# A change to a kernel

A Trainium2 kernel in Tile. Each change is traced through the code before it is run; then its result is given, and at the end why.

## The reference

~~~python
import math
import jax, jax.numpy as jnp
from jax import lax
import numpy as np
D_MODEL = 1024
BATCH = 1
SEQ = 4096
DEPTH = 1
D_MIX = D_MODEL
D_ATTN = D_MIX // 2
D_POOL = D_MIX - D_ATTN
HEAD_DIM = 64
N_Q_HEADS = D_ATTN // HEAD_DIM
N_KV_HEADS = 2
Q_PER_KV = N_Q_HEADS // N_KV_HEADS
D_KV = N_KV_HEADS * HEAD_DIM
WINDOW = 128
BLOCK = 128
N_BUCKETS = 32
MAX_DISTANCE = 128
POOL_WINDOWS = (2, 4, 8, 16)
N_POOL_GROUPS = len(POOL_WINDOWS)
POOL_GROUP = D_POOL // N_POOL_GROUPS
D_IN = 2 * D_ATTN + 2 * D_KV + 2 * D_POOL
EPS = 1e-6
NEG = -1e30
kernel_name = "hymba_bidir_swa_pool_hybrid"
def rmsnorm(x, g):
    xf = x.astype(jnp.float32)
    y = xf * lax.rsqrt(jnp.mean(xf * xf, axis=-1, keepdims=True) + EPS)
    return (y * g.astype(jnp.float32)).astype(x.dtype)
def t5_bucket(rel):
    nb = N_BUCKETS // 2
    max_exact = nb // 2
    ret = jnp.where(rel > 0, nb, 0)
    n = jnp.abs(rel)
    nf = jnp.maximum(n, 1).astype(jnp.float32)
    large = max_exact + (jnp.log(nf / max_exact) / math.log(MAX_DISTANCE / max_exact)
                         * (nb - max_exact)).astype(jnp.int32)
    large = jnp.minimum(large, nb - 1)
    return ret + jnp.where(n < max_exact, n, large)
def banded_attention(q, k, v, rel_bias, sink):
    B, S = q.shape[0], q.shape[1]
    nb = S // BLOCK
    qb = q.reshape(B, nb, BLOCK, N_KV_HEADS, Q_PER_KV, HEAD_DIM)
    pad = ((0, 0), (BLOCK, BLOCK), (0, 0), (0, 0))
    kp = jnp.pad(k, pad).reshape(B, nb + 2, BLOCK, N_KV_HEADS, HEAD_DIM)
    vp = jnp.pad(v, pad).reshape(B, nb + 2, BLOCK, N_KV_HEADS, HEAD_DIM)
    kw = jnp.concatenate([kp[:, :-2], kp[:, 1:-1], kp[:, 2:]], axis=2)
    vw = jnp.concatenate([vp[:, :-2], vp[:, 1:-1], vp[:, 2:]], axis=2)
    scale = HEAD_DIM ** -0.5
    s = jnp.einsum('bnqkgd,bnskd->bnkgqs', qb, kw).astype(jnp.float32) * scale
    qi = jnp.arange(BLOCK)[:, None]
    kj = jnp.arange(3 * BLOCK)[None, :]
    rel = (kj - BLOCK) - qi
    bias = rel_bias.astype(jnp.float32)[t5_bucket(rel)]
    bias = jnp.transpose(bias, (2, 0, 1)).reshape(N_KV_HEADS, Q_PER_KV, BLOCK, 3 * BLOCK)
    key_pos = jnp.arange(nb)[:, None] * BLOCK - BLOCK + jnp.arange(3 * BLOCK)[None, :]
    valid = (jnp.abs(rel) <= WINDOW)[None] & ((key_pos >= 0) & (key_pos < S))[:, None, :]
    s = jnp.where(valid[None, :, None, None], s + bias[None, None], NEG)
    sk = sink.astype(jnp.float32).reshape(1, 1, N_KV_HEADS, Q_PER_KV, 1, 1)
    m = jnp.maximum(jnp.max(s, axis=-1, keepdims=True), sk)
    p = jnp.exp(s - m)
    p = p / (jnp.sum(p, axis=-1, keepdims=True) + jnp.exp(sk - m))
    o = jnp.einsum('bnkgqs,bnskd->bnqkgd', p.astype(v.dtype), vw)
    return o.reshape(B, S, N_Q_HEADS * HEAD_DIM)
def multiscale_pool(u, pool_w, pool_scale):
    B, S, _ = u.shape
    uf = u.astype(jnp.float32)
    c = jnp.concatenate([jnp.zeros((B, 1, D_POOL), jnp.float32), jnp.cumsum(uf, axis=1)], axis=1)
    t = jnp.arange(S)
    outs = []
    for gi, w in enumerate(POOL_WINDOWS):
        left = w // 2
        right = w - 1 - left
        lo = jnp.maximum(t - left, 0)
        hi = jnp.minimum(t + right + 1, S)
        sl = slice(gi * POOL_GROUP, (gi + 1) * POOL_GROUP)
        cg = c[..., sl]
        mean = (cg[:, hi] - cg[:, lo]) / (hi - lo).astype(jnp.float32)[None, :, None]
        outs.append(mean - uf[..., sl])
    y = jnp.stack(outs, axis=2)
    y = jnp.einsum('bsgc,gcd->bsgd', y, pool_w.astype(jnp.float32)).reshape(B, S, D_POOL)
    return (y * pool_scale.astype(jnp.float32)).astype(u.dtype)
def setup_inputs(seed: int = 0) -> dict:
    key = jax.random.key(seed)
    ks = jax.random.split(key, 10)
    f32 = jnp.float32
    x = jax.random.normal(ks[0], (BATCH, SEQ, D_MODEL), f32)
    pre_norm_g = 1.0 + 0.05 * jax.random.normal(ks[1], (DEPTH, D_MODEL), f32)
    w_in = jax.random.normal(ks[2], (DEPTH, D_MODEL, D_IN), f32) * D_MODEL ** -0.5
    rel_bias = 0.5 * jax.random.normal(ks[3], (N_BUCKETS, N_Q_HEADS), f32)
    attn_sink = 0.5 * jax.random.normal(ks[4], (DEPTH, N_Q_HEADS), f32)
    pool_w = jax.random.normal(ks[5], (DEPTH, N_POOL_GROUPS, POOL_GROUP, POOL_GROUP), f32) * POOL_GROUP ** -0.5
    pool_scale = 1.0 + 0.1 * jax.random.normal(ks[6], (DEPTH, D_POOL), f32)
    w_out = jax.random.normal(ks[7], (DEPTH, D_MIX, D_MODEL), f32) * D_MIX ** -0.5
    post_norm_g = 1.0 + 0.05 * jax.random.normal(ks[8], (DEPTH, D_MODEL), f32)
    return {"x": x, "pre_norm_g": pre_norm_g, "w_in": w_in, "rel_bias": rel_bias,
            "attn_sink": attn_sink, "pool_w": pool_w, "pool_scale": pool_scale,
            "w_out": w_out, "post_norm_g": post_norm_g}
def reference(x, pre_norm_g, w_in, rel_bias, attn_sink, pool_w, pool_scale, w_out, post_norm_g):
    B, S, _ = x.shape
    splits = [D_ATTN, D_ATTN + D_KV, D_ATTN + 2 * D_KV,
              2 * D_ATTN + 2 * D_KV, 2 * D_ATTN + 2 * D_KV + D_POOL]
    for l in range(DEPTH):
        h = rmsnorm(x, pre_norm_g[l])
        proj = jnp.einsum('bsd,de->bse', h, w_in[l])
        q, k, v, g_a, u_p, g_p = jnp.split(proj, splits, axis=-1)
        q = q.reshape(B, S, N_Q_HEADS, HEAD_DIM)
        k = k.reshape(B, S, N_KV_HEADS, HEAD_DIM)
        v = v.reshape(B, S, N_KV_HEADS, HEAD_DIM)
        a = banded_attention(q, k, v, rel_bias, attn_sink[l]) * jax.nn.silu(g_a)
        p = multiscale_pool(u_p, pool_w[l], pool_scale[l]) * jax.nn.silu(g_p)
        mixed = jnp.einsum('bse,ed->bsd', jnp.concatenate([a, p], axis=-1), w_out[l])
        x = x + rmsnorm(mixed, post_norm_g[l])
    return x
_drawn_inputs = setup_inputs
def setup_inputs(seed=0):
    import zlib
    import numpy as np
    out = dict(_drawn_inputs(seed))
    spreads = {}
    factors = {'attn_sink': 8.0}
    for name, (base, spread) in spreads.items():
        noise = np.random.default_rng([zlib.crc32(name.encode()), seed]).standard_normal(out[name].shape)
        drawn = base * np.exp(spread * noise) if base else spread * noise
        out[name] = __import__('jax').numpy.asarray(drawn.astype(out[name].dtype))
    for name, factor in factors.items():
        out[name] = (out[name] * factor).astype(out[name].dtype)
    return out
~~~

## The kernel

This version passes the check below. Parts that the changes do not touch are left out, as marked.

~~~python
from contextlib import ExitStack
import numpy as np
import concourse.bass as bass
import concourse.tile as tile
from concourse import mybir
from concourse._compat import with_exitstack
F32 = mybir.dt.float32
F16 = mybir.dt.float16
BF16 = mybir.dt.bfloat16
I32 = mybir.dt.int32
AF = mybir.ActivationFunctionType
ALU = mybir.AluOpType
PSUM = bass.MemoryType.PSUM
DRAM = bass.MemoryType.DRAM
P = 128
S = 4096
D = 1024
KT = D // P
# ... lines 19 to 38 left out
O11, O12, O21, O22, OT1, OT2, OT4, OT3 = range(8)
HK = KT // 2
# ... lines 41 to 51 left out
def hybrid_layer(ctx: ExitStack, tc, io, out):
# ... lines 53 to 56 left out
    dram = ctx.enter_context(tc.tile_pool(name="dram", bufs=1, space=DRAM))
    gemm = ctx.enter_context(tc.tile_pool(name="gemm", bufs=1, space=PSUM))
    banks = [0]
    def bank(name):
        banks[0] += 1
        return gemm.tile([P, T], F32, name=name, tag=f"acc{banks[0] % 3}")
    g_pre = const.tile([P, KT], F32, name="g_pre")
    nc.sync.dma_start(g_pre, io["g_pre"])
    mhalf = const.tile([P, 1], F32, name="mhalf")
    nc.vector.memset(mhalf, -0.5)
    raw = const.tile([P, W_BUFS, D], F32, name="raw")
    yflat = const.tile([P, NH * BW + D], F32, name="ybig")
    ybig = yflat[:, : 4 * D].rearrange("p (s d) -> p s d", s=4)
    xt = const.tile([P, 3, 2, 2, HK, HALF], F16, name="xt")
    raw16 = raw.rearrange("p s d -> p (s d)").bitcast(F16)
    wa = const.tile([P, 3, 2, 7 * HK, HALF], F16, name="wa")
    wa_rows = wa.rearrange("p q a (s k) c -> p (q a) s (k c)", s=7)
    wb_h = raw16[:, : 6 * D].rearrange("p (j k c) -> p j k c", j=6, k=KT)
    wb_l = raw16[:, 6 * D :].rearrange("p (j k c) -> p j k c", j=6, k=KT)
    wkv = raw16[:, : 7 * D].rearrange("p (s a k c) -> p s a k c", s=7, a=2, k=HK)
    wq_a = raw16[:, 7 * D : 11 * D].rearrange("p (s a j k c) -> p s a j k c", s=2, a=2, j=2, k=HK)
    kk = [raw.rearrange("p s d -> p (s d)")[:, 22 * UT + UT * i : 23 * UT + UT * i] for i in range(2)]
    bias = yflat[:, : NH * BW].rearrange("p (h k) -> p h k", h=NH)
    gpost = yflat[:, NH * BW :]
    sc = const.tile([P, 18], F32, name="sc")
    isc = const.tile([P, 18], F32, name="isc")
    cg = const.tile([P, 8], F32, name="cg")
    usc = const.tile([P, 4], F32, name="usc")
    cga = const.tile([P, 2], F32, name="cga")
    invc = const.tile([P, NH], F32, name="invc")
    negc = const.tile([P, NH], F32, name="negc")
    nsink = const.tile([P, NH], F32, name="nsink")
    rowsc = const.tile([P, KT], F32, name="rowsc")
# ... lines 90 to 95 stand in the diff
    rs_scr = dram.tile([NM, T], F32, name="rs_scr")
    yp_scr = dram.tile([NB, P, 4, P], F32, name="yp_scr")
    ga_scr = dram.tile([NB, P, 4, P], F32, name="ga_scr")
    w_scr = dram.tile([8, P, 2, HK, 512], F16, name="w_scr")
# ... lines 100 to 105 stand in the diff
        m3 = comm.tile([P, 1], F32, name="m3", tag="m3")
        nc.vector.tensor_scalar(
            out=m3, in0=m2, scalar1=floor, scalar2=2.0 / (top * top), op0=ALU.max, op1=ALU.mult
        )
        m4 = comm.tile([P, 1], F32, name="m4", tag="m4")
        nc.vector.tensor_scalar(
            out=m4.bitcast(I32), in0=m3.bitcast(I32), scalar1=24, scalar2=127,
            op0=ALU.logical_shift_right, op1=ALU.bitwise_xor,
        )
        nc.vector.tensor_scalar(
            out=m4.bitcast(I32), in0=m4.bitcast(I32), scalar1=23, scalar2=None,
            op0=ALU.logical_shift_left,
        )
        n = dst.shape[1]
        nc.vector.tensor_scalar(
            out=dst, in0=m4 if n == 1 else m4.to_broadcast([P, n]), scalar1=2.0**63, scalar2=None,
            op0=ALU.mult,
        )
    with ExitStack() as actx:
        pa = actx.enter_context(tc.tile_pool(name="pa", bufs=2))
        pa1 = actx.enter_context(tc.tile_pool(name="pa1", bufs=1))
        psa = actx.enter_context(tc.tile_pool(name="psa", bufs=2, space=PSUM))
        ones16 = pa1.tile([P, P], BF16, name="ones16")
        nc.vector.memset(ones16, 1.0)
        ones32 = pa1.tile([P, P], F32, name="ones32")
        nc.vector.memset(ones32, 1.0)
        cbig = pa1.tile([P, 8, T], F32, name="cbig")
        edge = pa1.tile([P, 4, 16], F32, name="edge")
        pw = pa1.tile([P, 4, P], F32, name="pw")
        wsq = pa1.tile([P, 18], F32, name="wsq")
        osq = pa1.tile([P, KT], F32, name="osq")
        raw_free, c_free = list(range(W_BUFS)), list(range(8))
# ... lines 138 to 142 left out
        def due(t, fn, *args):
            plan.append((t, len(plan), fn, args))
# ... lines 145 to 149 left out
        def x_square(b, eng=None, src=None):
# ... lines 151 to 156 left out
            if eng is None:
                nc.scalar.activation(junk, src, AF.Square, scale=X_SQ, accum_out=acc)
            else:
                eng.tensor_tensor_reduce(
                    out=junk, in0=src, in1=src, scale=X_SQ**2, scalar=0.0,
# ... lines 162 to 171 left out
        def x_pair(b):
            return (
                cbig[:, 2 * b : 2 * b + 2].rearrange("p a d -> p (a d)").bitcast(F16)
                .rearrange("p (s a d) -> p s a d", s=2, a=2)
            )
        def x_high(b):
            nc.scalar.activation(
                x_pair(b)[:, :, 0], ybig[:, b].rearrange("p (s d) -> p s d", s=2), AF.Copy,
                scale=rs_t[0][:, 1, b : b + 1],
# ... lines 181 to 200 left out
        PLACE = {
            "A11": ("X", 0, Y11), "A12": ("X", 1, Y12), "A21": ("W", 0, Y21), "A22": ("W", 1, Y22),
            "S2": ("Y", 0, Y11), "S1": ("Y", 1, Y22), "S4": ("Z", 0, Y12), "S3": ("Z", 1, Y21),
# ... lines 204 to 240 left out
        def x_sum(name, eng=nc.vector):
            o, a, b, op = {
                "S1": (Y22, Y21, Y22, ALU.add), "S3": (Y21, Y11, Y21, ALU.subtract),
                "S2": (Y11, Y22, Y11, ALU.subtract), "S4": (Y12, Y12, Y11, ALU.subtract),
# ... lines 245 to 258 left out
        gb = g_pre.rearrange("p (k o) -> p k o", o=1).to_broadcast([P, KT, P])
# ... lines 260 to 278 left out
        def raw_load(key, src):
            if raw_free:
                nc.sync.dma_start(raw_get(key), src)
            else:
                raw_wait.append((key, src))
# ... lines 284 to 288 left out
        def gain_square():
            nc.vector.tensor_tensor(out=gg, in0=gb, in1=gb, op=ALU.mult)
        def w_fold(si):
            nc.vector.tensor_tensor(out=raw_k(si), in0=raw_k(si), in1=gb, op=ALU.mult)
        def w_fold_act(si, part):
            for k in range(4 * part, 4 * part + 4):
                nc.scalar.activation(
                    raw_k(si)[:, k], raw_k(si)[:, k], AF.Copy, scale=g_pre[:, k : k + 1]
# ... lines 297 to 308 left out
        def u_fold(j, half):
# ... lines 310 to 312 left out
            nc.vector.tensor_tensor(
                out=raw_k(A_U + j)[:, ks, :], in0=w_t.pop(("up", j, half)), in1=gb[:, ks, :],
# ... lines 315 to 322 left out
        def w_norm_raw(si, of):
            first = of not in n2_t
            if first:
                n2_t[of] = psa.tile([P, 2, P], F32, name=f"n2_{of}", tag="n2")
            sq = sq_t.pop(si)
            for k in range(KT):
                nc.tensor.matmul(
                    n2_t[of][:, 0 if first else 1], gg[:, k, :], sq[:, k, :],
                    start=(k == 0 and first), stop=(k == KT - 1), skip_group_check=True,
# ... lines 332 to 379 left out
        def w_high(si):
            nc.scalar.activation(w_place(si, 0), raw_k(si), AF.Copy, scale=sc[:, si : si + 1])
# ... lines 382 to 387 left out
        def t_sums(s1, eng=nc.vector):
# ... lines 389 to 406 left out
        def t_high(s1, i):
            nc.scalar.activation(
                t_place(s1, i, 0), t_src(s1, i), AF.Copy, scale=sc[:, s1 : s1 + 1]
            )
        def t_low(s1, i):
# ... lines 412 to 417 left out
            elif i > 1:
                c_free.append(tt_t[s1][i - 2])
        def wb_load():
# ... lines 421 to 438 left out
        def q_get(key):
            s = raw_get(key).bitcast(F16).rearrange("p (a d) -> p a d", a=2)
# ... lines 441 to 444 left out
        def q_high(c, g):
            s = q_get(("qo", c, g))
            s1 = pair_of(c)[0]
            nc.scalar.activation(s[:, 0], q_src(c, g), AF.Copy, scale=sc[:, s1 : s1 + 1])
# ... lines 449 to 457 left out
        def q_store(c, g):
            s = w_t.pop(("qo", c, g, "o"))
            for i, slot in enumerate(((0, 1), (2, 3), (7, 6), (5, 4))[g]):
                dst = kv_scr[slot] if c == KV else wq_scr[slot, :, :, c]
# ... lines 462 to 559 left out
        def out_square(k):
            junk = pa.tile([P, D], BF16, name=f"oj{k}", tag="sq")
            nc.scalar.activation(
                junk, raw_of(("o", k)), AF.Square, scale=rowsc[:, k : k + 1],
# ... lines 564 to 580 left out
        def wo_scale(kk):
            w = raw_of(("w", kk))
            nc.scalar.activation(w, w, AF.Copy, scale=rowsc[:, kk : kk + 1])
# ... lines 584 to 590 left out
        def wo_sum1(k):
# ... lines 592 to 595 left out
        def wo_sum2(k):
# ... lines 597 to 599 left out
        def wo_src(k, o):
            return {O11: ("w", k), O21: ("w", HK + k), OT1: ("t", k), OT4: ("w", k)}[o]
        def wo_pair(o):
            return raw_of(("p", o)).bitcast(F16).rearrange("p (a d) -> p a d", a=2)
# ... lines 604 to 606 left out
        def wo_low(k, o):
# ... lines 608 to 611 left out
            if o == OT4:
                for key in (("w", k), ("w", HK + k), ("t", k)):
                    raw_put(key)
        def wo_store(k, o):
            for i in range(2):
                nc.sync.dma_start(
                    w_scr[o + i, :, :, k, :], wo_pair(o)[:, :, i * 512 : i * 512 + 512]
# ... lines 619 to 644 left out
        def silu(si):
            nc.scalar.activation(
                plain_dest(si), acc_t.pop((0, si)), AF.Silu, scale=cg[:, si : si + 1]
# ... lines 648 to 724 left out
        def weight(si, a, k, slot=None):
# ... lines 726 to 770 left out
        STEPS = (
            ("A11", 0, "p1"), ("A12", 1, "c11"), ("S2", 4, "u2"), ("S1", 2, "u4"),
# ... lines 773 to 775 left out
        def product(m, op, q):
            name, slot, what = STEPS[op]
# ... lines 778 to 790 left out
            for k in range(HK):
                for wi, xi in ((0, 0), (1, 0), (0, 1)):
                    for c in range(2):
                        nc.tensor.matmul(
                            acc[:, c], wa[:, q, wi, slot * HK + k, c * P : (c + 1) * P], x[:, xi, k, :],
# ... lines 796 to 811 left out
        def join(m, q, b, part, n, h):
# ... lines 813 to 816 left out
            if q == QU:
                c_free.append(c_t.pop((m, q, part)))
        def silus(m, q, n, h, src):
            for i in range(2):
                si = 4 * q + 2 * n + i
                nc.scalar.activation(
                    dest(m, q, n, h)[:, i], src[:, i], AF.Silu, scale=cg[:, si : si + 1]
                )
        def gates(m, q, part, n, h):
            silus(m, q, n, h, cbig[:, c_t[m, q, part]].rearrange("p (c t) -> p c t", c=2))
            c_free.append(c_t.pop((m, q, part)))
# ... lines 828 to 900 left out
        for b, (s, c, h, l) in enumerate(
# ... lines 902 to 938 left out
        def pair_split(s1, t):
# ... lines 940 to 942 left out
            for i, si in enumerate((s1, s1 + 2)):
# ... lines 944 to 1020 left out
        def x_loads(m, *ts):
            for i, (a, b) in enumerate(ts):
# ... lines 1023 to 1031 left out
        cast(1, "A11", t1 - 6.0)
        cast(1, "A12", t1 - 4.7)
# ... lines 1034 to 1037 left out
        for i, name in enumerate(("S1", "S3", "S2", "S4")):
            due(t1 + 4.0 + 1.25 * i, x_sum, name)
        cast(1, "S2", t1 + 9.0)
        cast(1, "S1", t1 + 10.2)
# ... lines 1042 to 1051 left out
        def macro_x(m, t, op, s21, s4, s3, ys):
            cast(m, "S4", s4)
            cast(m, "S3", s3)
            if m > 1:
                cast(m, "S2", t + 8.7)
                cast(m, "S1", t + 9.7)
# ... lines 1058 to 1063 left out
            for y, d in zip((0, 3, 1, 2), ys):
                due(d, y_scale, m + 1, y)
            cast(m + 1, "A11", op(4) + 0.8)
            cast(m + 1, "A12", op(4) + 3.9)
# ... lines 1068 to 1071 left out
            for i, name in enumerate(("S1", "S3", "S2", "S4")):
# ... lines 1073 to 1076 left out
                due(t + spread, rs_spread, m)
        T0 = [0.0, t1] + [t1 + 21.0 + 14 * PT + MACRO * i for i in range(NM - 1)]
        def at_(m, t, fn, *args):
            due(T0[m] + t, fn, *args)
        def kv_level():
            k, v = SB + B_K, SB + B_V
            lev = n2_t["lev"] = comm.tile([P, 1], F32, name="lev", tag="lev")
            nc.vector.tensor_tensor(
                out=lev, in0=sc[:, v : v + 1], in1=isc[:, k : k + 1], op=ALU.mult
            )
        def kv_even():
            w = raw_of(SB + B_V)
            nc.scalar.activation(w, w, AF.Copy, scale=n2_t.pop("lev"))
        def kv_pair():
            k, v = SB + B_K, SB + B_V
            at_(1, 15.0, w_load, v, io["w_b"][B_V])
            at_(1, 27.0, w_fold_act, v, 0)
            at_(1, 29.6, w_fold_act, v, 1)
            at_(5, 2.0, w_load, k, io["w_b"][B_K])
            at_(5, 29.0, w_load, v, io["w_b"][B_V])
            for t, si, part in ((9.5, k, 0), (12.1, k, 1), (35.6, v, 0), (38.2, v, 1)):
                at_(5, t, w_fold_act, si, part)
            for si, m, t, n in ((v, 1, 37.9, 39.5), (k, 5, 20.0, 23.4)):
                at_(m, t, w_square, si)
                at_(m, n, w_norm, si)
                at_(m, n + 0.5, w_scale, si)
                at_(m, n + 1.2, w_scaled, si)
            at_(1, 41.0, raw_put, v)
            at_(5, 25.0, kv_level)
            at_(5, 41.0, kv_even)
            at_(6, 2.0, q_sums, KV)
            for g, (mm, h) in enumerate(((5, 43.3), (5, 49.3), (6, 5.4), (6, 8.0))):
# ... lines 1109 to 1125 stand in the diff
            s1, s2 = Q1 + c, Q1 + c + 2
            at_(m, d - 9.0, w_load, s1, io["w_b"][B_Q + c])
            at_(m, d - 8.9, w_load, s2, io["w_b"][B_Q + c + 2])
            for t, si, part in ((3.4, s1, 0), (6.0, s1, 1), (8.6, s2, 0), (11.2, s2, 1)):
                at_(m, d + t, w_fold_act, si, part)
            at_(m, d + 15.0, w_square, s1)
            at_(m, d + 17.0, w_square, s2)
            at_(m, d + 23.0, pair_norm, s1)
            at_(m, d + 23.5, pair_scale, s1)
            at_(m, d + 24.2, pair_scaled, s1)
            at_(*sums, q_sums, c)
            for g, (mm, h) in enumerate(parts):
                at_(mm, h, q_high, c, g)
                at_(mm, h + 1.2, q_low, c, g)
                at_(mm, h + 3.2, q_store, c, g)
        kv_pair()
        q_pair(0, 2, 0.0, (3, 2.0), (2, 24.4), (2, 27.0), (3, 5.4), (3, 6.6))
        q_pair(1, 3, 5.0, (4, 1.5), (3, 29.4), (3, 32.0), (4, 4.2), (4, 5.4))
        at_(1, 30.0, small_loads)
        at_(1, 41.0, gate_scale)
        at_(1, 41.4, out_scales)
        for k, (m, a, b) in enumerate((
            (1, 46.0, 59.0), (1, 58.0, 71.0), (1, 70.0, 77.5), (2, 20.5, 33.3), (2, 34.0, 46.4),
            (3, 1.2, 12.2), (3, 19.0, 30.0), (3, 21.0, 34.5),
        )):
            at_(m, a, out_load, k)
            at_(m, b, out_square, k)
        at_(3, 39.5, out_norm)
# ... lines 1154 to 1162 stand in the diff
        at_(7, 20.6, gain_load)
        at_(7, 34.0, load_x_first, 0)
        at_(7, 49.0, load_x_first, 1)
        for m in range(1, NM):
            at_(m, 13.0, y_store, m, 0)
            at_(m, 38.0 if m == 1 else 30.0, y_store, m, 1)
        for h in range(NH):
            at_(7, 28.0 + 1.2 * h, bias_head, h)
        at_(7, 37.0, bias_sinks)
        for m in range(1, NM):
            t0 = T0[m]
            if m == 1:
                quads, z = (QU, QP), t0 + 21.0
            else:
                quads, z = (QU, QP, QG), t0
            step = len(quads) * PT
            def op_at(i, z=z, step=step):
                return z + i * step
            if m == 1:
                macro_x(
                    1, t0, op_at, t0 + 15.0, op_at(2) + 0.3, op_at(2) + 1.5,
                    (t0 + 34.0, t0 + 35.2, t0 + 41.0, t0 + 43.6),
                )
                x_ahead(3, t0 + 10.0)
            else:
                macro_x(
                    m, t0, op_at, t0 + 11.5, t0 + 17.2, t0 + 19.1,
                    (t0 + 21.0, t0 + 22.2, t0 + 28.5, t0 + 29.7),
                )
                x_ahead(m + 2, t0)
            for i in range(7):
                for c, q in enumerate(quads):
                    t = op_at(i) + c * PT
                    due(t, product, m, i, q)
                    after(m, i, q, t + PT + 0.1)
        with tc.manual_schedule(engines={E.PE, E.DVE, E.Activation, E.Pool, E.SP}):
            for t, n, fn, args in sorted(plan, key=lambda s: s[:2]):
                fn(*args)
    pb = ctx.enter_context(tc.tile_pool(name="pb", bufs=2, reuse_waits="tile"))
# ... lines 1202 to 1235 stand in the diff
            return FIRST[name].rearrange("p a (k t) -> p a k t", k=HK)
        s = (7 * (m - 1) + QUADS.index(name)) % 4
        return xt[:, 1 + s // 2, s % 2]
    def x_half(u):
        return xt[:, 1 + ru(u)]
    def x_spare(u):
        return xt[:, 2 - u].rearrange("p s a k t -> p (s a) k t")
    def load_x(m, *names):
        for name in names if m < NM else ():
            src = {
                "A11": lambda: x_scr[2 * m][:, 0], "A12": lambda: x_scr[2 * m][:, 1],
                "A22": lambda: x_scr[2 * m + 1][:, 1],
                "S2": lambda: y_scr[m, 0][:, 0], "S1": lambda: y_scr[m, 0][:, 1],
                "S4": lambda: y_scr[m, 1][:, 0], "S3": lambda: y_scr[m, 1][:, 1],
            }[name]()
            nc.sync.dma_start(x_quad(m, name), src)
    wq_m = [
        xt[:, 0, i].rearrange("p a k t -> p (a k t)").rearrange(
            "p (a j k c) -> p a j k c", a=2, j=2, k=HK
        ) for i in range(2)
    ]
    def wq(slot):
        if slot < 2:
            return wq_a[:, slot]
        return wq_m[slot - 2] if slot < 4 else wq_b[slot - 4]
    def load_wq(i, slot):
        nc.sync.dma_start(
            wq(slot).rearrange("p a j k c -> p a (j k c)"),
            wq_scr[i].rearrange("p a j d -> p a (j d)"),
        )
    def load_kv():
# ... lines 1267 to 1288 left out
    def due(t, fn, *args):
        plan.append((t, len(plan), fn, args))
# ... lines 1291 to 1300 left out
    def scores(b, half):
        u, tl = b // 2, rb(b) % 2 * P
        kbs = keys(b)
        first = (rb(b) - 1 + kbs[0]) * P
# ... lines 1305 to 1309 left out
        for jj in range(2):
            for n, (qi, ki) in enumerate(((0, 0), (1, 0), (0, 1))):
                for r0, nr, lo, hi in parts:
                    k0 = first % RK + lo
# ... lines 1314 to 1321 left out
    def logits(b, half, i):
# ... lines 1323 to 1330 left out
        nc.vector.tensor_tensor_reduce(
            out=p_t[b, half][:, hh, :nk], in0=s_t[b, half][jj][:, gg, :nk],
            in1=bias[:, h, lo : lo + nk], scale=negc[:, h : h + 1], scalar=nsink[:, h : h + 1],
            op0=ALU.add, op1=ALU.min, accum_out=nm_t[b, half][:, hh : hh + 1],
        )
    def exps(b, half, i):
# ... lines 1337 to 1340 left out
        nc.scalar.activation(
            p[:, hh, :nk], p[:, hh, :nk], AF.Exp, bias=nm_t[b, half][:, hh : hh + 1],
            scale=-1.0, accum_out=den_t[b, half][:, hh : hh + 1],
# ... lines 1344 to 1370 left out
    def probs(b, half, i):
        nk = len(keys(b)) * P
        if i == ORDER[0]:
            pn_t[b, half] = pb.tile(
                [P, 2 * 4 * 3 * P], F16, name=f"pn{b}_{half}", tag="pn", bufs=PN_BUFS
            )
        nc.scalar.activation(
            prob_view(b, half)[:, 0, i], p_t[b, half][:, i, :nk], AF.Copy,
            scale=rd_t[b, half][:, 0, i : i + 1],
# ... lines 1380 to 1387 left out
    pt_all = wa_rows[:, 3:6, 4:7].rearrange("p w s (n q) -> p w (s n) q", q=P)
# ... lines 1389 to 1397 left out
    def softmax(b, half, t):
        starts.append(t)
# ... lines 1400 to 1416 left out
    def settled(entries):
# ... lines 1418 to 1427 left out
        for t, n, fn, args in sorted(entries, key=lambda s: s[:2]):
            if fn in on_dve + on_act + others:
# ... lines 1430 to 1444 left out
                for i, s in enumerate(starts):
                    for j, (a, b, c, most) in enumerate(spans):
# ... lines 1447 to 1467 left out
                if fn in (mean, rescale, add_x, store_sum):
# ... lines 1469 to 1476 left out
                    done.append((t, n, fn, args))
# ... lines 1478 to 1489 left out
            done.append((t, n, fn, args))
# ... lines 1491 to 1520 left out
    def v_tile(u):
        v_t[u] = pb.tile([P, 2, 2, P], F16, name=f"vv{u}", tag="v", bufs=3)
# ... lines 1523 to 1528 left out
    KV_STEPS = {
        "p1": ("A11", 0), "p2": ("A12", 1), "p6": ("S2", 4), "p5": ("S1", 2),
# ... lines 1531 to 1533 left out
    def kv_product(m, what, bank, onto=None):
        name, slot = KV_STEPS[what]
# ... lines 1536 to 1541 left out
        for k in range(HK):
            for wi, xi in ((0, 0), (1, 0), (0, 1)):
                nc.tensor.matmul(
                    acc, wkv[:, slot, wi, k, :], x[:, xi, k, :],
# ... lines 1546 to 1574 left out
    def high_v(u, m, src):
        v = vt_t[u] = pb.tile([P, 2, UT], F16, name=f"vt{u}", tag="vt", bufs=1)
# ... lines 1577 to 1591 left out
    def q_terms(acc, x, slot, first, last):
        w, n = wq(slot), 0
        for k in range(HK):
            for wi, xi in ((0, 0), (1, 0), (0, 1)):
                for jj in range(2):
                    nc.tensor.matmul(
                        acc[:, jj], w[:, wi, jj, k, :], x[:, xi, k, :],
                        start=(first and n == 0), stop=(last and n > 3 * 2 * HK - 3),
# ... lines 1600 to 1606 left out
    def q_tile(u, half):
        q_t[u, half] = pb.tile([P, 2, 2, UT], F16, name=f"q{u}_{half}", tag=f"q{half}", bufs=1)
        return q_t[u, half]
    def keep_q(u, half, key):
        split_h(q_tile(u, half)[:, 0], kv_t[key])
    def rest_q(u, half, key):
        q = q_t[u, half]
        split_l(q[:, 0], q[:, 1], kv_t.pop(key))
    def keep_kq(u, half, m, i):
        nc.scalar.copy(q_tile(u, half)[:, 0], kq[m, i])
    def rest_kq(u, half, m, i, eng=nc.gpsimd):
        q = q_t[u, half]
        eng.tensor_tensor(out=q[:, 1], in0=kq.pop((m, i)), in1=q[:, 0], op=ALU.subtract)
    kq = {}
    def q_product(m, what, bank, onto=None):
        name, slot = KV_STEPS[what]
        acc = q_acc((m, what), bank) if onto is None else kv_t[m, onto]
        q_terms(acc, x_quad(m, name), slot, onto is None, True)
    def q_keep(m):
        kq[m, 1] = pb.tile([P, 2, UT], F32, name=f"kq1_{m}", tag="kq1", bufs=1)
        nc.scalar.mul(kq[m, 1], kv_t[m, "p1"], QKV_EVAC)
    def q_join(m, what, i, o):
        if o == 2 and what == "p5":
            kq[m, 2] = pb.tile([P, 2, UT], F32, name=f"kq2_{m}", tag="kq2", bufs=1)
        nc.vector.scalar_tensor_tensor(
            out=kq[m, o], in0=kv_t[m, what], scalar=QKV_EVAC, in1=kq[m, i], op0=ALU.mult,
            op1=ALU.add,
        )
    def q_join3(m):
        acc = kv_t[m, "p3"]
        nc.vector.scalar_tensor_tensor(
            out=acc, in0=kq[m, 2], scalar=1.0 / QKV_EVAC, in1=acc, op0=ALU.mult, op1=ALU.add
# ... lines 1639 to 1645 stand in the diff
        p_ps = gemm.tile([P, 512], F32, name=f"ob{b}", tag=f"acc{bank}")
        o_lo = o_ps.rearrange("p h q -> p (h q)")[:, : 4 * QH].rearrange("p (h q) -> p h q", q=QH)
        o_hi = p_ps[:, : 4 * QH].rearrange("p (h q) -> p h q", q=QH)
        s0, s1 = sorted(s01 := [slot_t[b, half] for half in range(2)])
        o_t[b] = o_lo, o_hi, s01 != [s0, s1]
        p = pt_all[:, s0 : s1 + 1 : s1 - s0].rearrange(
            "p s (v g j k) q -> p v g s j k q", v=2, g=2, j=2
        )
        terms = ((0, 0), (1, 0), (0, 1))
        lo, hi, whole = slice(0, QH), slice(QH, P), slice(0, P)
        groups = (
            [(0, n, kb, whole) for n in range(3) for kb in (0, 1)]
            + [(1, n, kb, whole) for n in range(3) for kb in (1, 2)],
            [c for n in range(3) for c in ((0, n, 2, lo), (1, n, 0, hi))],
        )
        begun = set()
        for part, cuts in enumerate(groups):
            for m, (side, n, kb, rows) in enumerate(cuts):
                ku, kt = divmod(rb(b) - 1 + kb, 2)
                vi, pi = terms[n]
                for g in range(2):
                    a = slice(64 * g, 64 * g + 64)
                    nc.tensor.matmul(
                        (o_lo, o_hi)[side][a], v_t[ru(ku)][rows, vi, kt, a],
                        p[rows, pi, g, :, :, kb, (lo, hi)[side]],
                        start=(side, g) not in begun, stop=(part == 1 and m >= len(cuts) - 2),
                        skip_group_check=True,
                    )
                    begun.add((side, g))
    def values(b, bank=None):
        pt_free.extend(slot_t[b, half] for half in range(2))
# ... lines 1677 to 1681 left out
        for half in range(2):
            n = 0
            for i, kb in enumerate(kbs):
# ... lines 1685 to 1694 left out
    def gated(b, o, hi, ho, qs):
        nc.vector.scalar_tensor_tensor(
            out=at[b][:, ho, qs], in0=o[:, hi], scalar=cga[:, 0:1], in1=ga_t[b][:, ho, qs],
            op0=ALU.mult, op1=ALU.mult,
        )
    def gate_side(b, side):
# ... lines 1701 to 1706 left out
        for hi, ho in zip(*hs):
# ... lines 1708 to 1718 left out
    def high(u, name, f):
        if u:
            tag = {"12": "s1"}.get(name, name)
            y = pb.tile([P, 4, 2, P], F16, name=f"y{name}_{u}", tag=f"y{tag}", bufs=1)
# ... lines 1723 to 1747 left out
        yf[u, 2] = pb.tile([P, 4, P], F32, name=f"s1_{u}", tag="s1", bufs=1)
# ... lines 1749 to 1755 left out
    def sums(u, t, d=0.0):
# ... lines 1757 to 1759 left out
        pair(t + 1.4, u, "s2", a11)
# ... lines 1761 to 1766 left out
    def last_product(i, name, o, c, first):
        if first:
# ... lines 1769 to 1775 left out
        for k in range(HK):
            for yi, wi in ((0, 0), (0, 1), (1, 0)):
                nc.tensor.matmul(
                    last_z[i, c], y[:, k, yi, :], wo[o][:, wi, k // 2, k % 2, :],
                    start=(first and n == 0), stop=(not first and n == 3 * HK - 1),
# ... lines 1781 to 1788 left out
    def last_square(i, c):
        junk = pb.tile([P, 512], BF16, name=f"jkz{i}{c}", tag="junk", bufs=1)
        nc.scalar.activation(
            junk, last_z[i, c], AF.Square, scale=2.0**-5,
            accum_out=ss_t[0][:, 2 * i + c : 2 * i + c + 1],
        )
    def product(u, name, o, tag, acc=None):
# ... lines 1796 to 1799 left out
        for k in range(HK):
            for yi, wi in ((0, 0), (0, 1), (1, 0)):
                nc.tensor.matmul(
                    z_t[u, tag], y[:, k, yi, :], wo[o][:, wi, k // 2, k % 2, :],
# ... lines 1804 to 1818 left out
    def open_second(u):
        mo_t[u].append(pb.tile([P, D], F32, name=f"mo{u}_1", tag="mo1", bufs=1))
    def square(u, i, c, bank=None):
        junk = pb.tile([P, 512], BF16, name=f"jkb{u}_{i}{c}", tag="junk", bufs=1)
        src = mo_t[u][i][:, (LO, HI)[c]] if bank is None else z_t[u, bank]
        nc.scalar.activation(
            junk, src, AF.Square, scale=2.0**-5, accum_out=ss_t[u][:, 2 * i + c : 2 * i + c + 1]
# ... lines 1826 to 1832 left out
        eng.tensor_tensor(out=mo, in0=mo, in1=gpost[:, cs], op=ALU.mult)
    def add(u, dst, src, bank):
        (i, c), (k, e) = dst, src
        mo = mo_t[u]
        nc.vector.tensor_tensor(out=mo[i][:, c], in0=z_t[u, bank], in1=mo[k][:, e], op=ALU.add)
    def load_xr(u, i):
        b = 2 * u + 1 - i
        xr_t[b] = spare32(wb_h, b - 1) if b else spare32(wb_l, 0)
        nc.sync.dma_start(xr_t[b], io["x"][rb(b) * P : (rb(b) + 1) * P, :])
    def mean(u, i):
        ss = ss_t[u]
        ms = pb.tile([P, 1], F32, name=f"ms{u}_{i}", tag="ms")
        nc.vector.tensor_scalar(
            out=ms, in0=ss[:, 2 * i : 2 * i + 1], scalar1=ss[:, 2 * i + 1 : 2 * i + 2],
            scalar2=epss, op0=ALU.add, op1=ALU.add,
        )
        rs_t[u, i] = pb.tile([P, 1], F32, name=f"rs{u}_{i}", tag="rs")
        nc.gpsimd.tensor_tensor(out=rs_t[u, i], in0=ms, in1=mhalf, op=ALU.pow)
    def residual(u, i, cs):
        xr = xr_t[2 * u + 1 - i][:, cs]
        nc.vector.scalar_tensor_tensor(
            out=xr, in0=mo_t[u][i][:, cs], scalar=rs_t[u, i], in1=xr, op0=ALU.mult, op1=ALU.add
        )
    def rescale(u, i):
        mo = mo_t[u][i]
        nc.scalar.activation(mo, mo, AF.Copy, scale=rs_t[u, i])
    def add_x(u, i):
        b = rb(2 * u + 1 - i)
        nc.gpsimd.dma_start(mo_t[u][i], io["x"][b * P : (b + 1) * P, :], accum_op=ALU.add)
    def store_sum(u, i):
        b = rb(2 * u + 1 - i)
        nc.sync.dma_start(out[b * P : (b + 1) * P, :], mo_t[u][i])
# ... lines 1865 to 1872 stand in the diff
        due(now[0], fn, *args)
        now[0] += us
        return now[0]
    free = [0.0, 0.0]
    def visit(b, half):
        now[0] = max(now[0], free[0])
        t = max(pe(1.1, scores, b, half), free[1])
        softmax(b, half, t)
        free[:] = t + 2.9, t + 7.9
    def do_kv(u, i=2, late=0.0, k_high=0.0, k_low=0.5):
        pe(2.6, proj_k, u, i)
        t = pe(2.8, proj_v, u)
        due(t - 2.8 + late + k_high, keep_k, u)
        due(t - 2.8 + late + k_low, rest_k, u)
        due(t - 2.8 + late + k_low + 2.0, again_k, u)
        due(t + late, keep_v, u)
        due(t + 0.5 + late, rest_v, u)
    def do_q(u, half, i):
        t = pe(5.3, proj_q, u, half, i)
        due(t, keep_q, u, half, (u, half))
        due(t + 0.6, rest_q, u, half, (u, half))
    def attend(b, bank=None):
        t = pe(2.1 if bank is None else 1.8, values, b, bank)
        if bank is not None:
            due(t, gate_side, b, 1)
        due(t, gate, b)
        if b % 2:
            pair(t + 0.8, b // 2, "11", a11)
        else:
            sums(b // 2, t + 3.9)
    M, MK = 2.6, 1.3
    def mix_p1(u, f):
        due(pe(M, product, u, "11", O11, f), begin, u, f)
    def mix_p4(u, f):
        pe(M, product, u, "22", OT4, f)
    def mix_p2(u, f):
        t = pe(M, product, u, "12", O21, f, True)
        due(t, square, u, 0, 0, f)
        due(t + 0.1, gain11, u, f)
    def mix_p6(u, f):
        due(pe(M, product, u, "s2", OT2, f), add, u, (0, HI), (0, HI), f)
    def mix_p7(u, f, f4):
        t = pe(M, product, u, "s3", OT3, f)
        due(t - 0.1, open_second, u)
        due(t, add, u, (1, HI), (0, HI), f)
        due(t + 0.1, add, u, (1, LO), (1, HI), f4)
        due(t + 1.4, square, u, 1, 0)
        due(t + 2.0, gain, u, 1, LO)
    def mix_p5(u, f):
        t = pe(M, product, u, "s1", OT1, f)
        due(t, add, u, (1, HI), (1, HI), f)
        due(t + 0.7, square, u, 1, 1)
        due(t + 1.4, gain, u, 1, HI)
        finish(u, 1, t + 4.0)
    def mix_p3(u, f):
        t = pe(M, product, u, "s4", O22, f, True)
        due(t, add, u, (0, HI), (0, HI), f)
        due(t + 0.7, square, u, 0, 1)
        due(t + 1.4, gain, u, 0, HI)
        finish(u, 0, t + 4.0)
    def finish(u, i, t):
        due(t, mean, u, i)
        due(t + 2.2, rescale, u, i)
        due(t + 3.4, add_x, u, i)
        due(t + 8.0, store_sum, u, i)
    def turn_22(u, t):
        pair(t, u, "22", a22)
    def turn_12(u, t):
        pair(t, u, "12", a12)
    def quads_in(u, t):
        due(t, pool_in, u, 0)
        due(t + 10.0, pool_in, u, 1)
    u = NU - 1
    due(0.1, pool_in, u, 0)
    due(0.1, pool_in, u, 1)
# ... lines 1948 to 1957 stand in the diff
    def k_first(m, bank="o"):
        due(pe(MK, kv_product, m, "p1", bank), kv_keep, m)
    def k_second(m, bank="o"):
        w = NU - 1 - 2 * m
        t = pe(MK, kv_product, m, "p2", bank, "p1")
        due(t, high_k, w, m, "p1")
        due(t + 0.5, low_k, w, m, "p1")
        due(t + 2.5, again_k, w)
    def k_sum(m, what, bank, o):
        due(pe(MK, kv_product, m, what, bank), kv_join, m, what, 1, o)
    def v_first(m, bank):
        w = NU - 1 - 2 * m
        t = pe(MK, kv_product, m, "p3", bank)
        due(t, kv_join3, m)
        due(t + 0.5, high_v, w, m, "p3")
        due(t + 1.0, low_v, w, m, "p3")
        due(t + 1.8, turn_v, w)
    def v_second(m, bank):
        w = NU - 2 - 2 * m
        t = pe(MK, kv_product, m, "p7", bank)
        due(t, kv_join, m, "p7", 2, 2)
        due(t + 0.5, high_v, w, m, None)
        due(t + 1.1, rest_vv, w)
        due(t + 2.2, turn_v, w)
    def k_third(m, bank):
        w = NU - 2 - 2 * m
        t = pe(MK, kv_product, m, "p4", bank, "p7")
        due(t, kv_join, m, "p7", 1, 1)
        due(t + 0.5, high_k, w, m, None)
        due(t + 1.1, rest_kk, w)
    def q_first(m, bank):
# ... lines 1989 to 2015 left out
    due(now[0], load_x, 2, "A11")
    due(now[0] + 0.1, load_wq, 7, 2)
    q_sum(1, "p6", 2, 1)
    for m in range(1, NM):
# ... lines 2020 to 2040 left out
        else:
            due(now[0], load_wo, O22)
            pe(M, q_product, m, "p2", b1, "p1")
            due(now[0] + 2.0, load_wo, OT1)
# ... lines 2045 to 2052 left out
        if m > 1:
# ... lines 2054 to 2056 left out
            due(now[0], load_x, m + 1, "A11")
# ... lines 2058 to 2074 left out
        due(now[0], load_x, m + 1, "A12")
# ... lines 2076 to 2088 left out
        due(t, load_x, m + 1, "S2")
# ... lines 2090 to 2098 left out
        due(t, load_x, m + 1, "S1")
# ... lines 2100 to 2114 left out
    def at_(t, fn, *args):
        due(z + t, fn, *args)
# ... lines 2117 to 2132 left out
    def ending(u, i, tm, tr, split=False):
# ... lines 2134 to 2139 left out
        for n, cs in enumerate((LO, HI) if split else (slice(0, D),)):
            at_(tr + 0.7 * n, residual, u, i, cs)
            at_(tr + 1.3 + 0.7 * n, store, u, i, cs)
    at_(0.0, product, 2, "s3", OT3, 0)
    at_(2.6, open_second, 2)
    at_(2.6, product, 2, "s1", OT1, 1)
    at_(5.2, scores, 1, 0)
    at_(6.3, product, 1, "11", O11, 0)
    at_(8.9, product, 2, "s4", O22, 1, True)
    at_(11.5, values, 2)
    at_(13.6, scores, 1, 1)
    at_(14.7, product, 1, "22", OT4, 2)
    at_(17.3, product, 1, "12", O21, 0, True)
    at_(19.9, scores, 0, 0)
    at_(20.8, product, 1, "s2", OT2, 1)
    at_(23.4, product, 1, "s3", OT3, 0)
    at_(26.0, scores, 0, 1)
    at_(26.9, product, 1, "s1", OT1, 1)
    at_(29.5, values, 1)
    at_(31.6, product, 1, "s4", O22, 1, True)
    at_(34.2, last_product, 1, "22", O21, 0, True)
    at_(36.8, last_product, 1, "22", O22, 1, True)
    at_(39.4, last_product, 0, "12", O21, 0, True)
    at_(42.0, last_product, 0, "12", O22, 1, True)
    at_(44.6, values, 0)
    at_(45.9, last_product, 0, "11", O11, 0, False)
    at_(48.5, last_product, 0, "11", O12, 1, False)
    at_(51.1, last_product, 1, "21", O11, 0, False)
    at_(53.7, last_product, 1, "21", O12, 1, False)
# ... lines 2169 to 2192 left out
    cast(18.4, 18.6, 1, "s2", a11, V)
# ... lines 2194 to 2230 left out
    at_(17.4, load_wo, O12)
# ... lines 2232 to 2247 left out
def _edge_table():
    t = np.concatenate([np.arange(8), np.arange(S - 8, S)])
    rows = []
    for w in (2, 4, 8, 16):
        left, right = w // 2, w - 1 - w // 2
        rows.append(w / (np.minimum(t + right + 1, S) - np.maximum(t - left, 0)))
    return np.asarray(rows, np.float32)
def kernel(x, pre_norm_g, w_in, rel_bias, attn_sink, pool_w, pool_scale, w_out, post_norm_g):
# ... lines 2256 to 2259 left out
    wo = np.asarray(w_out).reshape(D, D)
# ... lines 2261 to 2264 left out
    wo_a = wo[:512].reshape(2, 4, 64, D).transpose(1, 0, 2, 3).reshape(512, D)
    key = np.arange(3 * P)[None, :] - P - np.arange(P)[:, None]
    arrays = {
# ... lines 2268 to 2277 left out
        "w_out": np.concatenate([wo_a, wo[512:]], axis=0).reshape(KT, P, D),
# ... lines 2279 to 2293 left out
~~~

## The check

Each version is built for the chip and then run in the instruction-level simulator with its race detector on. The run must end, and the outputs must be finite and agree with the reference within bounds. A version can fail by a data race, a semaphore race, a deadlock, NaN or inf, wrong values, a read of memory that it has not written, or a refusal by the build. The simulator fills memory that was never written with NaN and refuses most reads of bytes that still belong to an earlier tile. Tile gives a tile its slot at its first write; tiles of one tag take their slots in the order in which the code first writes them, while other ready work may be reordered; a deadlock over slots is found when the kernel is built.

## Change 1, to the kernel above

~~~diff
--- before.py
+++ after.py
@@ -90,6 +90,24 @@
     sigma = const.tile([P, 1], F32, name="sigma")
     epss = const.tile([P, 1], F32, name="epss")
     psc = const.tile([P, 4], F32, name="psc")
+    def wo_place(slot):
+        return wa_rows[:, 0:4, slot].rearrange("p (w h) (k c) -> p w h k c", w=2, k=2)
+    def wo_line(row):
+        return wa_rows[:, row, 0:4].rearrange("p (w h) (k c) -> p w h k c", w=2, k=2)
+    wo = {
+        O11: wo_place(0), O21: wo_place(1), OT4: wo_place(2), OT3: wo_place(3), OT2: wo_line(4),
+        OT1: wo_line(5), O22: wa_rows[:, 0:2, 4:6].rearrange("p w h (k c) -> p w h k c", k=2),
+    }
+    wo[O12] = wo[OT4]
+    wq_b = [
+        wa_rows[:, 0:2, 6].rearrange("p a (j k c) -> p a j k c", j=2, k=HK),
+        wa_rows[:, 2, 4:6].rearrange("p a (j k c) -> p a j k c", j=2, k=HK),
+    ]
+    ga_place = wa_rows[:, 2, 6].bitcast(F32).rearrange("p (h q) -> p h q", h=4)
+    FIRST = {
+        "A11": wa_rows[:, 5, 0:2], "A12": wa_rows[:, 5, 2:4], "S2": wa_rows[:, 0, 4:6],
+        "S1": wa_rows[:, 1, 4:6],
+    }
     f_row = dram.tile([NH, 512], F32, name="f_row")
     f_scr = dram.tile([NH, FR + 1, NF], F32, name="f_scr")
     x_scr = dram.tile([NU, P, 2, 2, HK, HALF], F16, name="x_scr")
@@ -100,6 +118,8 @@
     kv_scr = dram.tile([8, P, 2, 512], F16, name="kv_scr")
     wq_scr = dram.tile([8, P, 2, 2, 512], F16, name="wq_scr")
     y_scr = dram.tile([NM, 2, P, 2, 2, HK, HALF], F16, name="y_scr")
+    def load_wo(o):
+        nc.sync.dma_start(wo[o], w_scr[o].rearrange("p w (h k) c -> p w h k c", h=2))
     def scale_pow(dst, n2, floor, top, op=ALU.add):
         m2 = comm.tile([P, 1], F32, name="m2", tag="m2")
         nc.vector.tensor_reduce(out=m2, in_=n2, axis=mybir.AxisListType.X, op=op)
@@ -1109,17 +1129,17 @@
                 at_(mm, h, q_high, KV, g)
                 at_(mm, h + 1.2, q_low, KV, g)
                 at_(mm, h + 3.2, q_store, KV, g)
-        def wo_rows(k, m, first=6.0):
+        def wo_rows(k, m, scale, s1, s2, *highs):
             at_(m, -10.0, wo_load, k)
             at_(m, -9.9, wo_load, HK + k)
-            at_(m, 3.4, wo_scale, k)
-            at_(m, 4.5, wo_scale, HK + k)
-            at_(m, first - 0.3, wo_sum1, k)
-            for o, h in ((O11, first), (O21, 15.1), (OT1, 24.4), (OT4, 27.0)):
+            at_(m, scale, wo_scale, k)
+            at_(m, scale + 1.1, wo_scale, HK + k)
+            at_(m, s1, wo_sum1, k)
+            for o, h in zip((O11, O21, OT1, OT4), highs):
                 at_(m, h, wo_high, k, o)
                 at_(m, h + 1.2, wo_low, k, o)
                 at_(m, h + 3.2, wo_store, k, o)
-            at_(m, 25.7, wo_sum2, k)
+            at_(m, s2, wo_sum2, k)
         def load_x_first(u):
             nc.sync.dma_start(xt[:, 1 + u], x_scr[u])
         def q_pair(c, m, d, sums, *parts):
@@ -1154,9 +1174,12 @@
         at_(4, 1.2, out_sigma)
         at_(6, 3.0, bias_rows)
         at_(6, 1.0, bias_scales)
-        for k in range(HK):
-            wo_rows(k, 4 + k, (9.6, 6.0, 11.6, 6.0)[k])
-        at_(7, 31.5, wb_load)
+        for k, first in enumerate((9.6, 6.0, 11.6)):
+            wo_rows(k, 4 + k, 3.4, first - 0.3, 25.7, first, 15.1, 24.4, 27.0)
+        wo_rows(3, 7, 1.0, 3.2, 13.3, 3.5, 8.0, 12.0, 14.6)
+        for t, o in ((9.5, O11), (17.5, O21), (36.0, OT4), (42.0, OT2), (43.0, OT3)):
+            at_(7, t, load_wo, o)
+        at_(7, 23.0, wb_load)
         at_(7, 33.0, wq_x, 0)
         at_(7, 55.4, wq_x, 1)
         at_(7, 20.5, bias_load)
@@ -1202,34 +1225,15 @@
     pb1 = ctx.enter_context(tc.tile_pool(name="pb1", bufs=1, reuse_waits="tile"))
     ps_s = ctx.enter_context(tc.tile_pool(name="ps_s", bufs=1, space=PSUM, reuse_waits="tile"))
     ps_o = ctx.enter_context(tc.tile_pool(name="ps_o", bufs=1, space=PSUM, reuse_waits="tile"))
-    def wo_place(slot):
-        return wa_rows[:, 0:4, slot].rearrange("p (w h) (k c) -> p w h k c", w=2, k=2)
-    def wo_line(row):
-        return wa_rows[:, row, 0:4].rearrange("p (w h) (k c) -> p w h k c", w=2, k=2)
-    wo = {
-        O11: wo_place(0), O21: wo_place(1), OT4: wo_place(2), OT3: wo_place(3), OT2: wo_line(4),
-        OT1: wo_line(5), O22: wa_rows[:, 0:2, 4:6].rearrange("p w h (k c) -> p w h k c", k=2),
-    }
-    wo[O12] = wo[OT4]
     RK = 3 * UT
     k_all = pb1.tile([P, 2, RK + UT], F16, name="k_all")
-    wq_c = pb1.tile([P, 2, 2, HK, P], F16, name="wq_c")
-    wq_b = [
-        wa_rows[:, 0:2, 6].rearrange("p a (j k c) -> p a j k c", j=2, k=HK),
-        wa_rows[:, 2, 4:6].rearrange("p a (j k c) -> p a j k c", j=2, k=HK),
-        wq_c,
-    ]
-    gb = wa_rows[:, 2, 6].bitcast(F32).rearrange("p (h q) -> p h q", h=4)
+    wq_b.append(pb1.tile([P, 2, 2, HK, P], F16, name="wq_c"))
     p_all = pb1.tile([P, 4, BW], F32, name="p_all")
     q_t, v_t = {}, {}
     def rb(b):
         return NB - 1 - b
     def ru(u):
         return NU - 1 - u
-    FIRST = {
-        "A11": wa_rows[:, 5, 0:2], "A12": wa_rows[:, 5, 2:4], "S2": wa_rows[:, 0, 4:6],
-        "S1": wa_rows[:, 1, 4:6],
-    }
     QUADS = ("A11", "A12", "S2", "S1", "S4", "S3", "A22")
     def x_quad(m, name):
         if m == 1 and name in FIRST:
@@ -1639,7 +1643,7 @@
         )
     ga_t, o_t = {}, {}
     def load_ga(b):
-        ga_t[b] = gb
+        ga_t[b] = ga_place
         nc.sync.dma_start(ga_t[b], ga_scr[rb(b)])
     def values_cut(b, bank):
         o_ps = ps_o.tile([P, 4, P], F32, name=f"o{b}", tag="o")
@@ -1865,8 +1869,6 @@
     def store(u, i, cs):
         b = 2 * u + 1 - i
         nc.sync.dma_start(out[rb(b) * P : (rb(b) + 1) * P, cs], xr_t[b][:, cs])
-    def load_wo(o):
-        nc.sync.dma_start(wo[o], w_scr[o].rearrange("p w (h k) c -> p w h k c", h=2))
     now = [0.0]
     dummy = pb1.tile([P, 1], F32, name="dummy")
     def pe(us, fn, *args):
@@ -1948,10 +1950,8 @@
     due(3.1, load_ga, NB - 1)
     for t, names in ((3.5, ("A11", "A12")), (12.0, ("S2", "S1"))):
         due(t, lambda names=names: load_x(1, *names))
-    for t, o in ((8.0, O11), (18.0, O21), (34.0, OT2), (41.0, OT3), (49.0, OT4)):
-        due(t, load_wo, o)
     for slot in (4, 5, 6):
-        due(18.0 + slot, load_wq, slot, slot)
+        due(9.0 + slot, load_wq, slot, slot)
     do_q(u, 0, 2)
     due(now[0] - 2.0, lambda: nc.scalar.activation(dummy, mhalf, AF.Exp))
     do_kv(u, 0, 0.0, 0.2, 0.8)
~~~

### Trace

1. Hunks in order.
 - Hunk 1 moves `wo_place`, `wo_line`, `wo`, `wq_b` (two entries), `ga_place` (formerly `gb`) and `FIRST` up beside the constants. All are views of `wa`.
 - Hunk 2 moves `load_wo` below `y_scr`.
 - Hunk 3 gives `wo_rows` explicit times for scale, sums and highs.
 - Hunk 4 keeps k = 0..2 as before, compresses k = 3 in macro 7, issues five `load_wo` in macro 7 of the first phase, and moves `wb_load` from 31.5 to 23.0.
 - Hunk 5 drops the old definitions and appends `wq_c` to `wq_b`.
 - Hunk 6 makes `load_ga` use `ga_place`.
 - Hunk 7 removes the old `load_wo`.
 - Hunk 8 removes the five phase-two loads and moves `load_wq` of slots 4, 5, 6 from 22, 23, 24 to 13, 14, 15.

2. Names. Is every name bound before use? `wa_rows` stands above the views. `w_scr` stands above `load_wo`, and the plan runs later still. `wq_b.append(...)` makes index 2 `wq_c`, so `wq_b[slot - 4]` for slot 6 finds it. The first phase has its own `gb = g_pre.rearrange(...)`, which `u_fold` and `w_fold` close over; the rename to `ga_place` leaves that binding alone. `load_wo` and `wo_load` are different functions. The new loops bind `k`, `first`, `t`, `o` in the outer function, while the printed helpers use parameters or locals of those names. No printed line conflicts.

3. Do k = 0..2 keep their schedule? Old: scale 3.4 and 4.5, sum1 at first-0.3, highs first, 15.1, 24.4, 27.0, sum2 at 25.7. New call: `3.4, first - 0.3, 25.7, first, 15.1, 24.4, 27.0` with `scale + 1.1` = 4.5. Identical.

4. k = 3: `wo_rows(3, 7, 1.0, 3.2, 13.3, 3.5, 8.0, 12.0, 14.6)`.
 - Loads at -10.0 and -9.9; scales at 1.0 and 2.1; sum1 at 3.2, after both scales.
 - O11: high 3.5, low 4.7, store 6.7.
 - O21: 8.0, 9.2, 11.2.
 - OT1: 12.0, 13.2, 15.2.
 - sum2 at 13.3, after OT1's low at 13.2 and O21's low at 9.2.
 - OT4: 14.6, 15.8, 17.8.
 The old spacing was low at 25.6, sum2 at 25.7, OT4 at 27.0, so the relation is kept: nothing reads `("w", k)` or `("t", k)` for an older product after sum2.

5. Raw slots. `raw16` holds 12D fp16 (`wb_l` begins at 6D and has j = 6), so there are six slots. k = 3 holds two w and one t, plus a pair slot; the OT1 pair (12.0–15.2) and the OT4 pair (14.6–17.8) overlap, giving five. In macro 6 the last KV store is at 11.2 and k = 2 ends at 30.2, before k = 3 loads late in that macro. Five fit in six.

6. `wb_load` at 23.0. The raw slots of k = 3 are given back by OT4's low at 15.8 and its store at 17.8. The weights that the raw views `wkv` and `wq_a` hold come from `kv_scr` and `wq_scr`, whose last printed writers are the KV stores at (6, 11.2) and the q stores of macros 2 to 4. The body of `wb_load` is left out; nothing printed writes raw between 17.8 and 23.0.

7. Are the `w_scr` reads after their writes? `wo_store(k, o)` writes `w_scr[o]` and `w_scr[o + 1]`. O11 (index 0): last store 6.7, load 9.5. O21 (2): 11.2, load 17.5. OT4 (6): 17.8, load 36.0. OT2 (5, written with OT1): 15.2, load 42.0. OT3 (7, written with OT4): 17.8, load 43.0. Each column k of all four is written first. The Trainium skill says that issue on one DMA queue does not order a later read behind a write and that the completion semaphore is needed; `w_scr` is a Tile DRAM tile, so that wait is generated from the access history.

8. The main suspicion: do the loads overwrite product weights of macro 7 before PE code reads them? The products read `wa[:, q, wi, slot * HK + k, ...]`, and `wa_rows` row = 2q + wi. With z = t0, op i of quad c is planned at (3i + c)·PT. PT is left out; a product is 24 matmuls of 256 columns, by the skill's warm gap about 0.109 us each, so PT is about 2.6.
 - O11, rows 0–3 slot 0: op 0 (A11, slot 0), last quad planned at 5.2; load 9.5.
 - O21, slot 1: op 1, last quad at 5·PT = 13; load 17.5.
 - OT4, slot 2: op 3 (S1, slot 2), last quad at 11·PT = 28.6 to 29; load 36.0.
 Whichever quad numbers hold rows 0–3, the latest position was taken, so the order of QU, QP, QG does not matter.

9. OT3 (slot 3, rows 0–3, 43.0) and OT2 (row 4, slots 0–3, 42.0) depend on which op uses slot 3. The tail of `STEPS` is left out. Were slot 3 op 5, its third quad would be planned at 17·PT = 44.5, after 43.0, and would read output weights: wrong values. Evidence: `QUADS` lists S4, S3, A22 after S1. `q_store` places groups at `((0, 1), (2, 3), (7, 6), (5, 4))`; `load_wq, 7, 2` puts scratch 7 into slot 2, the S1 weight T1, so scratch 2 (B12) has no product and scratch 3 is the plain B22, which pairs with S4. Slot 3 therefore belongs to op 4, whose last quad is at 14·PT = 36.4 to 37. Loads at 42.0 and 43.0 follow by a wide margin. This closes by inference from the printed tables, not by the line itself.

10. Do the early-filled places get overwritten before their readers? Filled: rows 0–3 slots 0–3, row 4 slots 0–3. Other phase-two users: `FIRST` A11/A12 on row 5 slots 0–3, S2 on row 0 and S1 on row 1 at slots 4–5; `wq_b` on rows 0–1 slot 6 and row 2 slots 4–5; `ga_place` on row 2 slot 6; `pt_all` on rows 3–5 slots 4–6. All disjoint. OT1 (row 5) and O22 (rows 0–1, slots 4–5) are not among the early five and keep their later loads. O12 shares OT4's place and is loaded in the ending by `at_(17.4, load_wo, O12)`, while `at_(14.7, product, 1, "22", OT4, 2)` precedes it.

11. `load_wq` at 13, 14, 15: targets rows 0–1 slot 6, row 2 slots 4–5, and `wq_c`. The S2/S1 load at 12.0 touches slots 4–5 of rows 0 and 1 only. The first-phase weights there were last read by products traced earlier. No overlap.

12. Can SP block itself? Under `manual_schedule` a `load_wo` waiting on a PE product holds the SP queue. Every such wait points to an instruction earlier in the plan, and no earlier PE work needs a later SP transfer. No cycle forms. No allocation grows.

13. Weighing: riskiest is the OT3 load at 43.0 over slot 3, closed by B22 sitting in slot 3 with S4 as op 4; the OT2 load leans on the same fact. Unseen bodies (`wb_load`, the `STEPS` tail) leave some risk. The forecast is that the check will be passed.

Verdict before the run: it passes the check (chance of passing: 85 in 100).

### Result

The version passed the check.

## Why change 1 passed

A near version produced NaN or inf:

~~~text
NonfiniteError: w_scr_92 has 131072 nan elements, 25%
~~~

From that version to this one:

~~~diff
--- before.py
+++ after.py
@@ -1130,15 +1130,15 @@
                 at_(mm, h + 1.2, q_low, KV, g)
                 at_(mm, h + 3.2, q_store, KV, g)
-        def wo_rows(k, m, first=6.0):
+        def wo_rows(k, m, scale, s1, s2, *highs):
             at_(m, -10.0, wo_load, k)
             at_(m, -9.9, wo_load, HK + k)
-            at_(m, 3.4, wo_scale, k)
-            at_(m, 4.5, wo_scale, HK + k)
-            at_(m, first - 0.3, wo_sum1, k)
-            for o, h in ((O11, first), (O21, 15.1), (OT1, 24.4), (OT4, 27.0)):
+            at_(m, scale, wo_scale, k)
+            at_(m, scale + 1.1, wo_scale, HK + k)
+            at_(m, s1, wo_sum1, k)
+            for o, h in zip((O11, O21, OT1, OT4), highs):
                 at_(m, h, wo_high, k, o)
                 at_(m, h + 1.2, wo_low, k, o)
                 at_(m, h + 3.2, wo_store, k, o)
-            at_(m, 25.7, wo_sum2, k)
+            at_(m, s2, wo_sum2, k)
         def load_x_first(u):
             nc.sync.dma_start(xt[:, 1 + u], x_scr[u])
@@ -1175,9 +1175,10 @@
         at_(6, 3.0, bias_rows)
         at_(6, 1.0, bias_scales)
-        for k in range(HK):
-            wo_rows(k, 4 + k, (9.6, 6.0, 11.6, 6.0)[k])
-        for t, o in ((9.5, O11), (17.5, O21), (32.0, OT4), (33.0, OT2), (41.0, OT3)):
+        for k, first in enumerate((9.6, 6.0, 11.6)):
+            wo_rows(k, 4 + k, 3.4, first - 0.3, 25.7, first, 15.1, 24.4, 27.0)
+        wo_rows(3, 7, 1.0, 3.2, 13.3, 3.5, 8.0, 12.0, 14.6)
+        for t, o in ((9.5, O11), (17.5, O21), (36.0, OT4), (42.0, OT2), (43.0, OT3)):
             at_(7, t, load_wo, o)
-        at_(7, 31.5, wb_load)
+        at_(7, 23.0, wb_load)
         at_(7, 33.0, wq_x, 0)
         at_(7, 55.4, wq_x, 1)
~~~

The change moves reads of `w_scr` into the first phase, where part of it is still being written. The break could come at O21: `load_wo(o)` reads all of `w_scr[o]`, including the k = 3 column, which `wo_rows` stores during macro 7 itself.

In this version `wo_rows(3, 7, 1.0, 3.2, 13.3, 3.5, 8.0, 12.0, 14.6)` puts O21's high at 8.0, and `at_(m, h + 3.2, wo_store, k, o)` stores it at 11.2. The load at `(17.5, O21)` is later. The other early loads also follow their stores: 6.7 before 9.5 (O11), 15.2 before 42.0 (OT2), 17.8 before 36.0 (OT4) and 43.0 (OT3).

The near version kept O21's high at 15.1 for k = 3, so its store came at 18.3, after the load at 17.5. The plan is emitted in sorted time order, so the load had no earlier write of the k = 3 column to wait on. One entry holds 128·2·4·512 = 524288 elements; a missing k column is 131072, the message's 25%. The message names neither entry nor column, but by the planned times only O21 was loaded before its store.

The deciding rule is the check's: never-written memory is NaN. The emission order comes from `sorted(plan, ...)` in the code.

On a chip. No chip run of this version is shown, and a pass in the simulator leaves that open.

The trace in hindsight. The forecast was right. Step 7 decided it: it set every early load against its last store, with O21 at 11.2 before 17.5, the pair the near version reverses. Step 13 ranked the OT3 load as riskier.

Step 11 says that the weights "were last read by products traced earlier" without showing it: steps 8 and 9 traced slots 0 to 3, while these loads into `wa` land in slots 4, 5 and 6.

Step 9 guessed op 4 for slot 3 from tables, with the tail of `STEPS` left out. Step 6 rested on the unseen body of `wb_load`, and step 8 on an estimated PT. The pass shows these placements did no harm in the simulator; it does not confirm the op number.

To carry over. When a load of a scratch tensor is moved earlier in a planned schedule, compare its time with the last store of every column it reads, especially the column produced in the same macro step.
